# A change to a kernel

A Trainium2 kernel in raw Bass. Each change is traced through the code before it is run; then its result is given, and at the end why.

## The inputs

From the reference program:

~~~python
D_MODEL = 1024
BATCH = 1
SEQ = 256
DEPTH = 2
N_MIXERS = 3
D_PLE = 256
NORM_EPS = 1e-6
Q_BLOCK = 128
NEG_INF = -1e30
MLA_HEADS = 16
MLA_Q_RANK = 384
MLA_KV_RANK = 256
MLA_NOPE = 64
MLA_ROPE = 32
MLA_V = 64
ROPE_THETA = 10000.0
DIL_PATTERNS = ((128, 1), (512, 4), (2048, 16))
DIL_GROUPS = len(DIL_PATTERNS)
DIL_HEADS = 16
DIL_HEAD_DIM = 64
REL_BUCKETS = 32
REL_MAX_DIST = 2048
FOX_HEADS = 16
FOX_HEAD_DIM = 64
D_FF = -(-8 * D_MODEL // (3 * 256)) * 256
HEAD_DIM = 64
N_MIX_HEADS = D_MODEL // HEAD_DIM
CONV_WIDTH = D_MODEL // 4
CONV_GROUPS = CONV_WIDTH // HEAD_DIM
RET_HEADS = (N_MIX_HEADS - CONV_GROUPS) // 2
MOBA_HEADS = N_MIX_HEADS - CONV_GROUPS - RET_HEADS
RET_WIDTH = RET_HEADS * HEAD_DIM
MOBA_WIDTH = MOBA_HEADS * HEAD_DIM
IN_COLS = 4 * RET_WIDTH + 3 * MOBA_WIDTH + 3 * CONV_WIDTH
CONV_K = 3
RET_CHUNK = 128
MOBA_BLOCK = 256
MOBA_TOPK = 3
MOBA_Q_CHUNK = 16
REL_MAX_DIST_2 = 128
ROPE_BASE = 10000.0
DN_ALPHA = (2.0 * DEPTH) ** 0.25
def setup_inputs(seed=0):
    out = dict(first_inputs(seed))
    for name, value in second_inputs(seed + 1).items():
        if name != "x":
            out[name + "_2"] = value
    return out
def setup_inputs(seed=0):
    import zlib
    import numpy as np
    out = dict(_drawn_inputs(seed))
    spreads = {}
    factors = {'rel_bias_2': 4.709}
    for name, (base, spread) in spreads.items():
        noise = np.random.default_rng([zlib.crc32(name.encode()), seed]).standard_normal(out[name].shape)
        drawn = base * np.exp(spread * noise) if base else spread * noise
        out[name] = jnp.asarray(drawn.astype(out[name].dtype))
    for name, factor in factors.items():
        out[name] = (out[name] * factor).astype(out[name].dtype)
    return out
~~~

## The kernel

This version passes the check below. Parts that the changes do not touch are left out, as marked.

~~~python
from contextlib import ExitStack, contextmanager
import math
import numpy as np
import concourse.bass as bass
from concourse import mybir
F32 = mybir.dt.float32
F32R = mybir.dt.float32r
I32 = mybir.dt.int32
BF16 = mybir.dt.bfloat16
ALU = mybir.AluOpType
ACT = mybir.ActivationFunctionType
AX = mybir.AxisListType
P = 128
SEQ = 256
TB = SEQ // P
D = 1024
KT = D // P
D_FF = 2816
FT = D_FF // P
BANK = 512
W = 2048
SLOTS = 3
# ... lines 23 to 25 left out
MLA_GROUP = 4
MLA_STEPS = 16 // MLA_GROUP
DIL = ((128, 1), (512, 4), (2048, 16))
NG = len(DIL)
PAIRS = 8
HD = 64
RH = 6
RW = RH * HD
BUCKETS = 32
CAUSAL_W = P + 2 * P
SPAN = 3 * P
# ... lines 37 to 41 left out
PROJ_N, FFN_OUT_N = KT // 2, FT // 2
# ... lines 43 to 64 left out
FIRST = (C_TAIL0, C_TAIL1, C_L2 + len(MIX2_WIDTHS), C_L3 + len(MIX2_WIDTHS))
C_WO = FIRST
# ... lines 67 to 69 left out
C_PROJ = tuple(c + PROJ_N for c in C_GATE)
C_MIX = (C_MLA_A, C_DIL, C_L2, C_L3)
TURN_TILES = (8, 5, 8, 8, 8, 8, 8, 8, 3, 8, 8, 3, 8)
(T_MLA, T_MLA_C, T_FFN0, T_PLE0, T_DIL, T_FFN1, T_PLE1,
 T_MIX2, T_RET2, T_FFN2, T_MIX3, T_RET3, T_FFN3) = range(len(TURN_TILES))
# ... lines 75 to 81 stand in the diff
YS = (("wo", 0), ("out", 0), ("proj", 0), ("wo", 1), ("out", 1), ("proj", 1), ("wo", 2), ("out", 2), ("wo", 3), ("out", 3))
def turn_at(t):
    return TURN_AT.get(t, (4, 5, 6, 7))
def y_at(name, l):
    return Y_AT.get((name, l), (0, 2))
# ... lines 87 to 90 left out
def build(nc, x, pT, positions, inv_freq, gain_fm, shift_fm, gain_rows, onehot, rel_table, rel_table_2, causal, decay,
# ... lines 92 to 96 left out
    with ctx:
        def sb(name, shape, dt=F32, at=ctx):
            return at.enter_context(nc.sbuf_tensor(name, shape, dt))
        def sem(name):
            return ctx.enter_context(nc.semaphore(name))
# ... lines 102 to 108 left out
        ot_hi = sb("ot_hi", [P, KT, SEQ], F32R)
        ot_lo = sb("ot_lo", [P, KT, SEQ], F32R)
# ... lines 111 to 113 left out
        ident = sb("ident", [P, P])
        mask = sb("mask", [P, CAUSAL_W])
# ... lines 116 to 118 left out
        mconv = sb("mconv", [P, 2, 2, 3])
# ... lines 120 to 133 left out
        mean12 = sb("mean12", [P, 2 * RH])
        nmax = sb("nmax", [P, 2 * RH])
        rsum = sb("rsum", [P, 2 * RH])
        rinv = sb("rinv", [P, 2 * RH])
# ... lines 138 to 143 left out
        with ExitStack() as part:
# ... lines 145 to 158 left out
            prob0 = sb("prob0", [P, MLA_GROUP * CAUSAL_W], F32, part)
            probT0 = sb("probT0", [P, MLA_GROUP * 3, P], F32, part)
        with ExitStack() as part:
            dqk = sb("dqk", [P, 2, NG, 2, SEQ], F32, part)
            dv = sb("dv", [P, 2, TB, NG, 2, HD], F32, part)
            dbias = sb("dbias", [P, 2, 2, 3 * NG * P], F32, part)
            prob1 = sb("prob1", [P, 3 * NG * P], F32, part)
            probT1 = sb("probT1", [P, 3 * NG, P], F32, part)
            rb_dil = sb("rb_dil", [P, SEQ], F32, part)
        with ExitStack() as part:
            ret = sb("ret", [P, TB, 4 * RW], F32, part)
            rqk = sb("rqk", [P, RH, SEQ], F32, part)
            sc2 = sb("sc2", [P, RH, CAUSAL_W], F32, part)
            dec = sb("dec", [P, RH, CAUSAL_W], F32, part)
            mqk = sb("mqk", [P, RH // 2, 2, SEQ], F32, part)
# ... lines 174 to 182 stand in the diff
        unused = [s[:, :, :].rearrange("p a t -> p (a t)").bitcast(BF16)[:, 0:D] for s in staging]
        def table_of(tab, turns, t, kt):
            return tab[:, turns.index(t), kt:kt + 1]
        landed = [sem(f"landed{s}") for s in range(SLOTS)]
        hi_split = sem("hi_split")
        lo_split = sem("lo_split")
        chunk_used = sem("chunk_used")
# ... lines 190 to 201 left out
        mbias_in = sem("mbias_in")
        dec_in = sem("dec_in")
# ... lines 204 to 249 left out
        mqk_copied = sem("mqk_copied")
        mv_copied = sem("mv_copied")
        cv_copied = sem("cv_copied")
        ret_roped = sem("ret_roped")
        ret_turned = sem("ret_turned")
        rqk_ready = sem("rqk_ready")
        ret_scored = sem("ret_scored")
        ret_decayed = sem("ret_decayed")
        ret_summed = sem("ret_summed")
        m_scored = sem("m_scored")
        m_maxed = sem("m_maxed")
        m_exped = sem("m_exped")
        m_probs = sem("m_probs")
        m_turned = sem("m_turned")
        m_pt = sem("m_pt")
        m_summed = sem("m_summed")
        m_hi = sem("m_hi")
        m_ready = sem("m_ready")
        cv_ready = sem("cv_ready")
# ... lines 269 to 272 left out
        def _(sp):
            for tb in range(TB):
                sp.dma_start(h[:, tb, :], x[tb * P:(tb + 1) * P, :]).then_inc(x_in[tb], 16)
            def stream(name, at, u, i, per, first):
                c = at + u
                width = STAGE_WIDTHS[name][u]
                off = sum(STAGE_WIDTHS[name][:u])
                if c >= SLOTS:
                    sp.wait_ge(lo_split, c - SLOTS + 1 + per * i)
                src = weights[name][first, :, off:off + width]
                sp.dma_start(raw[:, c % SLOTS, 0:width], src).then_inc(landed[c % SLOTS], 16)
            at = 0
# ... lines 285 to 299 left out
        def _(pool):
            pool.dma_start(ident[:, :], identity).then_inc(ident_in, 16)
            for dst, src in ((gains[:, :, :], gain_fm), (shifts[:, :, :], shift_fm), (mask[:, :], causal), (fconv[:, :, :, :], ffn_conv), (mconv[:, :, :, :], mix_conv),
                             (rcos[:, :, :], ret_cos), (rsin[:, :, :], ret_sin), (inv_f[:, :], inv_freq),
                             (pos_i[:, :], positions)):
                pool.dma_start(dst, src).then_inc(const_in, 16)
# ... lines 306 to 310 left out
            def lo_part(c, turn):
                s = c % SLOTS
                pool.wait_ge(hi_split, c + 1 + turn * SLOTS)
                nc.gpsimd.tensor_tensor(w_lo[:, s, :], raw[:, s, :], w_hi[:, s, :].bitcast(F32),
                                        ALU.subtract).then_inc(lo_split, 1)
# ... lines 316 to 321 left out
        def _(pe):
            def mm(dst, lhsT, rhs, start, stop):
                return nc.tensor.matmul(dst, lhsT, rhs, start=start, stop=stop)
# ... lines 325 to 338 left out
            def arrive(t, kt):
                if t is not None and kt % 2 == 0:
                    pe.wait_ge(xt_ready, BANKS_BEFORE[t] + kt // 2 + 1)
            def rows_product(c, cols, kts, lhs, banks, first, last, more=0, t=None):
# ... lines 343 to 350 left out
                ins.then_inc(chunk_used, 1)
            def tiles_product(c, bank, more=0, t=None):
                hi, lo = chunk(c, 2 * P, more)
                for half in range(2):
                    f = slice(half * P, (half + 1) * P)
                    for kt in range(KT):
                        if half == 0:
                            arrive(t, kt)
# ... lines 359 to 373 stand in the diff
                        for nb in range(2):
                            mm(dst[nb], a_hi, lo[:, j, col[nb]], False, False)
                        for nb in range(2):
                            ins = mm(dst[nb], a_lo, hi[:, j, col[nb]], False, stop)
                    if y and m == n - 1 and tb == 0:
                        ins.then_inc(y0_ready, 1)
                ins.then_inc(chunk_used, 1)
            def turn(t, src, ready):
                for tb in range(TB):
                    ready(tb)
                    for kt in range(TURN_TILES[t]):
                        at = (kt % 2) * SEQ + tb * P
# ... lines 386 to 397 left out
            def ffn(l):
                def pair(u, i, t=None):
                    j = u
                    if u >= SLOTS:
                        pe.wait_ge(hidden_ready, l * FT + j - SLOTS + 1 + SLOTS * i)
# ... lines 403 to 411 left out
                        pair(SLOTS + u, i)
                for u in range(full * SLOTS, FT):
                    pair(u, 0)
                for m in range(FFN_OUT_N):
# ... lines 416 to 422 stand in the diff
            def ple(l, t):
                turn(t, h, block_ready(t))
                for m in range(PROJ_N):
                    arrive(t, 2 * m)
                    wide_chunk(C_GATE[l], m, PROJ_N, xt, (0, 2))
# ... lines 428 to 443 left out
            turn(T_MLA_C, a_rows, lambda tb: pe.wait_ge(a_copied, TB))
# ... lines 445 to 454 left out
            def mla_turn(step):
                pe.wait_ge(roped, step + 1)
                for n, qk in enumerate((q_rows, k_rows)):
                    for hh in range(MLA_GROUP):
                        for tb in range(TB):
                            bank, off = 3 + 2 * n + hh // 2, (hh % 2) * SEQ + tb * P
# ... lines 461 to 474 left out
            def mla_sum(step, bank_free):
# ... lines 476 to 478 left out
                for hh in range(MLA_GROUP):
                    rows = slice(64 * (hh % 2), 64 * (hh % 2) + 64)
                    off = (hh // 2) * SEQ
                    far = MLA_GROUP + 2 * hh
# ... lines 483 to 525 left out
            def d_scores(pair, par, hh):
# ... lines 527 to 529 left out
                rows = slice(64 * hh, 64 * hh + 64)
# ... lines 531 to 541 left out
            def d_values_sum(pair, par, hh, first=False):
# ... lines 543 to 545 left out
                rows = slice(64 * hh, 64 * hh + 64)
# ... lines 547 to 595 left out
            for l in (2, 3):
# ... lines 597 to 600 left out
                for b in range(3):
                    if b == 2:
                        pe.wait_ge(ret_copied, 3 * n + 1)
                    for half in range(2):
                        rows_product(c + 2 * b + half, BANK, range(4 * half, 4 * half + 4), xt,
                                     [psum[:, 2 * (b % 2) + tb, :] for tb in range(TB)], half == 0, half == 1, 0,
                                     t if b == 0 else None)
                for b in range(3):
                    tiles_product(c + 6 + b, 4 + b)
# ... lines 610 to 618 stand in the diff
                for f in range(RH):
                    for tb in range(TB):
# ... lines 621 to 668 stand in the diff
            def hi_part(c, more=0, turns=0):
                s = c % SLOTS
                act.wait_ge(landed[s], 16 * (c // SLOTS + 1) + 16 * turns)
                if c >= SLOTS:
                    act.wait_ge(chunk_used, c - SLOTS + 1 + more)
                nc.scalar.activation(w_hi[:, s, :], raw[:, s, :], ACT.Copy).then_inc(hi_split, 1)
            def ahead(c, more=0, turns=0):
                if c + 2 < CHUNKS:
                    hi_part(c + 2, more, turns)
            def turn_hi(t, dst):
                for b in range(TURN_BANKS[t]):
                    act.wait_ge(turned, BANKS_BEFORE[t] + b + 1)
                    kts = range(2 * b, min(2 * b + 2, TURN_TILES[t]))
                    bank = psum[:, turn_at(t)[b], :]
                    if t in SHIFTED:
                        if b >= 2:
                            act.wait_ge(xt_ready, BANKS_BEFORE[t] + b - 1)
                        for j, kt in enumerate(kts):
                            ins = nc.scalar.activation(staging[b % 2][:, j, :], bank[:, j * SEQ:(j + 1) * SEQ], ACT.Identity,
                                                       scale=table_of(gains, GAINED + SHIFTED, t, kt),
                                                       bias=table_of(shifts, SHIFTED, t, kt))
# ... lines 690 to 697 left out
            def squares(tb, src, col):
                nc.scalar.activation(unused[tb], src, ACT.Square, accum_out=stat[:, col:col + 1]).then_inc(squared, 1)
            def squares_y(y):
                for tb in range(TB):
                    if tb == 0:
                        act.wait_ge(y0_ready, YS.index(y) + 1)
                    else:
                        act.wait_ge(chunk_used, y_chunk(*y) + 1)
# ... lines 706 to 712 left out
            def load_gain(row, slot):
                act.dma_start(gbuf[:, slot, :], gain_rows[row:row + 1, :].to_broadcast([P, D])).then_inc(g_in[slot], 16)
            def ffn(l):
                func = ACT.Silu if l < 2 else ACT.Gelu
                def tile(u, i):
                    ahead(C_IN[l] + u, SLOTS * i, i)
                    act.wait_ge(conv_ready, l * FT + u + 1 + SLOTS * i)
                    nc.scalar.activation(gate[:, u % SLOTS, :], conv[:, u % SLOTS, :], func).then_inc(gate_ready, 1)
# ... lines 721 to 730 left out
            def load_norm(count):
                act.wait_ge(h_rows, count)
                for slot in range(2):
                    load_gain(4 + 2 * count + slot, slot)
            def ple(l, t):
# ... lines 736 to 738 left out
                act.wait_ge(chunk_used, C_PROJ[l])
# ... lines 740 to 753 left out
            nc.scalar.activation(p_hi[:, :, :, :], p_raw[:, :, :, :], ACT.Copy).then_inc(p_hi_ready, 1)
# ... lines 755 to 759 left out
            act.wait_ge(chunk_used, 3)
# ... lines 761 to 807 left out
            def mla_exp(step):
                act.wait_ge(maxed, step + 1)
                for m in range(2 * MLA_GROUP):
# ... lines 811 to 813 left out
                    ins = nc.scalar.activation(prob0[:, part], prob0[:, part], ACT.Exp, bias=nmax[:, m:m + 1],
                                               accum_out=rsum[:, m:m + 1])
# ... lines 816 to 855 left out
            def load_dbias(pair, slot):
                of_head = bias_tiles[0:NG * 16, :, :].rearrange("(g r) q k -> r q g k", g=NG)
                for hh in range(2):
                    src = of_head[pair * 2 + hh]
                    act.dma_start(dbias[:, slot, hh, 0:3 * P].rearrange("p (g k) -> p g k", g=NG),
                                  src[:, :, P:]).then_inc(dbias_in[slot], 16)
                    act.dma_start(dbias[:, slot, hh, 3 * P:].rearrange("p (g k) -> p g k", g=NG),
                                  src).then_inc(dbias_in[slot], 16)
            def d_chunk(u, pair0, more, turns):
                ahead(C_DIL + 6 * pair0 + u, 6 * more, turns)
            def d_copy(par, pair0, more):
                act.wait_ge(chunk_used, C_DIL + 6 * pair0 + 6 + 6 * more)
# ... lines 868 to 871 left out
            def d_exp(pair, hh):
                act.wait_ge(d_maxed, 2 * pair + hh + 1)
                for qb, part in enumerate((slice(0, 3 * P), slice(3 * P, 9 * P))):
                    ins = nc.scalar.activation(prob1[:, part], prob1[:, part], ACT.Exp, bias=nmax[:, qb:qb + 1],
                                               accum_out=rsum[:, qb:qb + 1])
                ins.then_inc(d_exped, 1)
            def d_pcopy(pair, hh):
                act.wait_ge(d_turned, 2 * pair + hh + 1)
                nc.scalar.activation(probT1[:, :, :].rearrange("p j q -> p (j q)"),
                                     flat[:, 5 * BANK:5 * BANK + 9 * P], ACT.Copy).then_inc(d_pt, 1)
            def d_out(pair):
                act.wait_ge(d_summed, pair + 1)
                nc.scalar.activation(ot_hi[:, bass.ds(pair, 1), :].rearrange("p j t -> p (j t)"), psum[:, 2, 0:SEQ],
                                     ACT.Copy).then_inc(d_hi, 1)
# ... lines 886 to 925 left out
            ple(1, T_PLE1)
            load_gain(5, 1)
            for l in (2, 3):
                n = l - 2
# ... lines 930 to 937 stand in the diff
                    ahead(c + 2 * b)
                    ahead(c + 2 * b + 1)
                    act.wait_ge(chunk_used, c + 2 * b + 2)
                    src = psum[:, 2 * (b % 2):2 * (b % 2) + 2, :]
                    if b < 2:
                        ins = nc.scalar.activation(ret[:, :, b * BANK:(b + 1) * BANK], src, ACT.Copy)
# ... lines 944 to 947 left out
                for b in range(3):
                    ahead(c + 6 + b)
                    act.wait_ge(chunk_used, c + 7 + b)
                    ins = nc.scalar.activation(mqk[:, b].rearrange("p a t -> p (a t)"), psum[:, 4 + b, :], ACT.Copy)
                ins.then_inc(mqk_copied, 1)
                for b in range(3):
                    ahead(c + 9 + b)
# ... lines 955 to 985 stand in the diff
        @block.vector
        def _(dve):
            v = nc.vector
            steps = [0, None, 0]
            def step(ins):
                steps[0] += 1
                ins.then_inc(dve_step, 1)
                dve.wait_ge(dve_step, steps[0] if steps[1] is None else steps[0] + steps[1] * steps[2])
# ... lines 994 to 1042 left out
            def add_rms_y(y, slot, load):
                dve.wait_ge(g_in[slot], 16 * load)
                for tb in range(TB):
# ... lines 1046 to 1048 left out
                    v.scalar_tensor_tensor(h[:, tb, :], t1[:, tb, :], rstd[:, 2 + tb:3 + tb], h[:, tb, :],
                                           ALU.mult, ALU.add).then_inc(rows_ready, 1)
            def turn_lo(t, hi, lo):
                for b in range(TURN_BANKS[t]):
                    dve.wait_ge(turned_hi, BANKS_BEFORE[t] + b + 1)
                    kts = range(2 * b, min(2 * b + 2, TURN_TILES[t]))
                    bank = psum[:, turn_at(t)[b], :]
# ... lines 1056 to 1068 left out
            def ffn(l):
                def tile(u, i):
                    bank = psum[:, 4 + u % SLOTS, :]
                    j = u if i is None else u + SLOTS * i
                    dve.wait_ge(chunk_used, C_IN[l] + j + 1)
                    if l < 2:
                        v.tensor_tensor(conv[:, u % SLOTS, :], bank[:, 0:SEQ], rb_ffn[:, :], ALU.mult).then_inc(conv_ready, 1)
                    else:
                        cw = [fconv[:, l - 2, j, k:k + 1] if i is None else fconv[:, l - 2, bass.ds(j, 1), k:k + 1].rearrange("p a k -> p (a k)")
                              for k in range(3)]
                        s = conv[:, u % SLOTS, :]
                        step(v.tensor_scalar(s, bank[:, 0:SEQ], cw[2], None, ALU.mult))
                        step(v.scalar_tensor_tensor(s[:, 1:], bank[:, 0:SEQ - 1], cw[1], s[:, 1:], ALU.mult, ALU.add))
                        v.scalar_tensor_tensor(s[:, 2:], bank[:, 0:SEQ - 2], cw[0], s[:, 2:], ALU.mult,
                                               ALU.add).then_inc(conv_ready, 1)
                    dve.wait_ge(gate_ready, l * FT + j + 1)
                    hi = ht_hi[:, j, :] if i is None else ht_hi[:, bass.ds(j, 1), :].rearrange("p a t -> p (a t)")
                    lo = ht_lo[:, j, :] if i is None else ht_lo[:, bass.ds(j, 1), :].rearrange("p a t -> p (a t)")
                    hid = conv[:, u % SLOTS, :]
                    if l < 2:
                        step(v.tensor_tensor(hid, bank[:, SEQ:2 * SEQ], rb_ffn[:, :], ALU.mult))
                        step(v.tensor_tensor(hid, hid, gate[:, u % SLOTS, :], ALU.mult))
                    else:
                        step(v.tensor_tensor(hid, gate[:, u % SLOTS, :], bank[:, SEQ:2 * SEQ], ALU.mult))
                    step(v.tensor_copy(hi, hid))
                    v.tensor_tensor(lo, hid, hi.bitcast(F32), ALU.subtract).then_inc(hidden_ready, 1)
# ... lines 1095 to 1100 left out
            def ple(l, t):
                turn_lo(t, xt_hi, xt_lo)
                for tb in range(TB):
# ... lines 1104 to 1106 left out
                    else:
                        dve.wait_ge(chunk_used, C_PROJ[l] + 1)
                    step(v.tensor_tensor(t1[:, tb, :], t1[:, tb, :], flat[:, (4 + 2 * tb) * BANK:(6 + 2 * tb) * BANK], ALU.mult))
                    v.tensor_tensor(h[:, tb, :], h[:, tb, :], t1[:, tb, :], ALU.add).then_inc(rows_ready, 1)
            def layer_norm(y, last=False):
                for tb in range(TB):
                    if tb == 0:
                        dve.wait_ge(y0_ready, YS.index(y) + 1)
                    else:
                        dve.wait_ge(chunk_used, y_chunk(*y) + 1)
# ... lines 1117 to 1166 left out
            v.tensor_scalar(ang[:, 1], ang[:, 2], -1.0, math.pi / 2, ALU.mult, ALU.add).then_inc(ang_ready, 1)
            dve.wait_ge(p_hi_ready, 1)
            v.tensor_tensor(p_lo[:, :, :, :], p_raw[:, :, :, :], p_hi[:, :, :, :].bitcast(F32),
                            ALU.subtract).then_inc(p_ready, 1)
# ... lines 1171 to 1173 left out
            rsqrt_of((6, 7), {6 + k: stat[:, TB + k:TB + k + 1] for k in range(TB)}, 1.0 / MLA_KV, RMS_EPS).then_inc(ra_ready, 1)
            turn_lo(T_MLA_C, xt_hi, xt_lo)
            dve.wait_ge(sincos, 1)
            half = ROPE // 2
            step(v.tensor_copy(k_rot[:, :, :], a_rows[:, :, MLA_Q + MLA_KV:]))
# ... lines 1179 to 1186 stand in the diff
                rotate(q_rows[:, :, :, NOPE:NOPE + half], q_rows[:, :, :, NOPE + half:],
                       cos_p[:, :, :].unsqueeze(2).to_broadcast(heads), sin_p[:, :, :].unsqueeze(2).to_broadcast(heads),
                       [rtmp[:, k] for k in range(4)]).then_inc(roped, 1)
            def mla_kT(at):
                dve.wait_ge(qk_turned, at + 1)
                v.tensor_copy(kT[:, :, :].rearrange("p h t -> p (h t)"), flat[0:MLA_HD, 5 * BANK:7 * BANK]).then_inc(k_ready, 1)
            def mla_values(at):
# ... lines 1194 to 1209 stand in the diff
            def mla_out(at):
                dve.wait_ge(o_hi, at + 1)
                v.tensor_tensor(ot_lo[:, bass.ds(2 * at, 2), :].rearrange("p j t -> p (j t)"), psum[:, 7, :],
                                ot_hi[:, bass.ds(2 * at, 2), :].rearrange("p j t -> p (j t)").bitcast(F32),
                                ALU.subtract).then_inc(ot_ready, 1)
# ... lines 1215 to 1238 left out
            def d_qk(u, par, pair):
                dve.wait_ge(chunk_used, C_DIL + 6 * pair + u + 1)
                v.tensor_tensor(dqk[:, par, u], psum[:, u % 2, :].rearrange("p (a t) -> p a t", a=2),
                                rb_dil[:, :].unsqueeze(1).to_broadcast([P, 2, SEQ]), ALU.mult).then_inc(dqk_copied, 1)
            def d_step(pair, par, loads, ahead=True):
                dve.wait_ge(dbias_in[par], 16 * 4 * loads)
                for hh in range(2):
                    bias = dbias[:, par, hh, :]
# ... lines 1247 to 1252 left out
                    v.tensor_reduce(nmax[:, 1:2], prob1[:, 3 * P:], AX.X, ALU.max, negate=True).then_inc(d_maxed, 1)
# ... lines 1254 to 1256 left out
                    v.tensor_scalar(prob1[:, 3 * P:], prob1[:, 3 * P:], rinv[:, 1:2], None, ALU.mult).then_inc(d_probs, 1)
# ... lines 1258 to 1262 left out
                v.tensor_tensor(ot_lo[:, sl, :].rearrange("p j t -> p (j t)"), psum[:, 2, 0:SEQ],
                                ot_hi[:, sl, :].rearrange("p j t -> p (j t)").bitcast(F32), ALU.subtract).then_inc(d_ready, 1)
# ... lines 1265 to 1278 left out
            for l in (2, 3):
# ... lines 1280 to 1285 left out
                for part in range(2):
# ... lines 1287 to 1289 left out
                    tmp = [t1[:, :, :].rearrange("p b f -> p (b f)")[:, k * size:(k + 1) * size]
                           .rearrange("p (b h d) -> p b h d", b=TB, h=RH) for k in range(4)]
                    ins = rotate(qk[:, :, :, 0:HD // 2], qk[:, :, :, HD // 2:],
                                 rcos[:, :, :].unsqueeze(2).to_broadcast(shape), rsin[:, :, :].unsqueeze(2).to_broadcast(shape), tmp)
# ... lines 1294 to 1325 stand in the diff
                rsqrt(2 * RH)
# ... lines 1327 to 1345 stand in the diff
                turn_lo(T_FFN[l], xt_hi, xt_lo)
                norm_after_turn(1 + 2 * n)
                ffn(l)
                if l == 2:
# ... lines 1350 to 1353 left out
STAGE_WIDTHS = {name: ws for name, _, ws in STAGES}
CONSTS = 9
def bucket_rows():
    d = (2 * P - 1 - np.arange(SPAN)).astype(np.int64)
    rows = np.zeros((BUCKETS + 1, NG + 1, SPAN), np.float32)
    for g in range(NG + 1):
        far = 2048 if g < NG else 128
# ... lines 1361 to 1370 left out
        rows[bucket[valid], g, np.nonzero(valid)[0]] = 1.0
        rows[BUCKETS, g, ~valid] = NEG
    return rows
def constants():
    q, k = np.arange(P)[:, None], np.arange(P)[None, :]
    tri = np.where(k <= q, 0.0, NEG).astype(np.float32)
    causal = np.concatenate([tri, np.zeros((P, P), np.float32), tri], axis=1)
# ... lines 1378 to 1384 stand in the diff
    inv_mla = (np.float32(10000.0) ** (-np.arange(ROPE // 2, dtype=np.float32) / np.float32(ROPE // 2))).astype(np.float32)
    return {
        "causal": causal, "decay": decay, "ret_cos": rows(np.cos(ang)), "ret_sin": rows(np.sin(ang)),
        "inv_freq": np.ascontiguousarray(np.broadcast_to(inv_mla, (P, ROPE // 2))),
        "onehot": bucket_rows(), "identity": np.eye(P, dtype=np.float32),
    }
def tile(w, kts, cols):
    t = w.reshape(-1, P, w.shape[1])[kts.start:kts.stop][:, :, cols]
    return t.transpose(1, 0, 2).reshape(P, -1)
# ... lines 1394 to 1397 left out
def wide(w):
    return [tile(w, range(k, k + 2), slice(0, D)) for k in range(0, w.shape[0] // P, 2)]
def paired(w, n, left, right, step=P):
    return [tile(w, range(0, KT), np.r_[left + j * step:left + j * step + P, right + j * step:right + j * step + P])
            for j in range(n)]
def by_three(w, cols):
    return [tile(w, r, cols) for r in (range(0, 3), range(3, 6), range(6, 8))]
def pack(a):
# ... lines 1406 to 1422 left out
    for i in range(PAIRS):
        at = lambda g, kind: (3 * g + kind) * D + i * P
        vcols = np.concatenate([np.arange(at(g, 2), at(g, 2) + P) for g in range(NG)])
        steps.append([paired(wd, 1, at(g, 0), at(g, 1))[0] for g in range(NG)] + by_three(wd, vcols))
    out["w_dil"] = steps
    for l in (2, 3):
        w = a["w_in_2"][l - 2]
# ... lines 1430 to 1438 stand in the diff
def kernel(**inputs):
    import concourse.bacc as bacc
    from concourse.bass_utils import run_bass_kernel_spmd
    a = {name: np.asarray(v) for name, v in inputs.items()}
# ... lines 1443 to 1465 left out
        return nc.dram_tensor(name, list(array.shape), mybir.dt.from_np(array.dtype), kind="ExternalInput").ap()
# ... lines 1467 to 1472 left out
~~~

## The check

Each version is built for the chip and then run in the instruction-level simulator with its race detector on. The run must end, and the outputs must be finite and agree with the reference within bounds. A version can fail by a data race, a semaphore race, a deadlock, NaN or inf, wrong values, a read of memory that it has not written, or a refusal by the build. The simulator fills memory that was never written with NaN and refuses most reads of bytes that still belong to an earlier tile. The race detector takes semaphore waits and drains, with what follows from them, as order. Queue order serves between TensorE's matmuls and transposes, except in the row-tile case below; on another engine it does not order a compute instruction's write after an earlier compute instruction's read, whatever the distance. It also counts as data races, when nothing orders them, two engines on one PSUM bank and 32-partition quadrant, reads included; two matmuls from different row tiles of one tiling mode into one bank and quadrant; and two Pool instructions in which different Q7 cores both read or both write the same 16 partitions, the cores being counted from each operand's start partition. A wait on an engine's compute instruction covers its earlier compute instructions. Most reads of SBUF or PSUM bytes last written under another tensor's name are refused, padding included.

## Change 1, to the kernel above

~~~diff
--- before.py
+++ after.py
@@ -75,7 +75,8 @@
 T_FFN = (T_FFN0, T_FFN1, T_FFN2, T_FFN3)
 TURN_BANKS = tuple((n + 1) // 2 for n in TURN_TILES)
 BANKS_BEFORE = tuple(sum(TURN_BANKS[:t]) for t in range(len(TURN_TILES)))
-TURN_AT = {T_MLA_C: (0, 1, 2), T_FFN0: (7, 0, 1, 2), T_DIL: (0, 1, 2, 3), T_FFN1: (5, 6, 7, 2), T_MIX2: (0, 1, 2, 3)}
+TURN_AT = {T_MLA_C: (0, 1, 2), T_FFN0: (7, 0, 1, 2), T_DIL: (0, 1, 2, 3), T_FFN1: (5, 6, 7, 2), T_MIX2: (0, 1, 2, 3),
+           T_RET2: (6, 7), T_RET3: (6, 7)}
 Y_AT = {("wo", 0): (3, 5), ("wo", 1): (0, 3)}
 GAINED = (T_MLA, T_MLA_C, T_FFN0, T_DIL, T_FFN1)
 SHIFTED = (T_FFN2, T_MIX3, T_FFN3)
@@ -174,9 +175,14 @@
             mvr = sb("mvr", [P, TB, RH, HD], F32, part)
             cv = sb("cv", [P, 3, 2, SEQ], F32, part)
             mbias = sb("mbias", [P, RH, CAUSAL_W], F32, part)
-        probT2 = ret[:, :, :].rearrange("p b f -> p (b f)")[:, 0:3 * RH * P].rearrange("p (j q) -> p j q", q=P)
+        probT2 = mbias[:, :, :].rearrange("p h k -> p (h k)").rearrange("p (j q) -> p j q", q=P)
+        def by_head(a, k):
+            return a.rearrange("p (h k) -> p h k", k=k)
         psum = ctx.enter_context(nc.psum_tensor("psum", [P, 8, BANK], F32))
         flat = psum[:, :, :].rearrange("p b n -> p (b n)")
+        logits = psum[:, 2:2 + RH, 0:CAUSAL_W]
+        near, far = slice(0, P), slice(P, CAUSAL_W)
+        probs_turned = flat[:, 8 * BANK - RH * CAUSAL_W:]
         def y_rows(y, tb):
             return flat[:, y_at(*y)[tb] * BANK:y_at(*y)[tb] * BANK + D]
         staging = (gate, conv)
@@ -359,15 +365,15 @@
                         ins = split_w(psum[:, bank, half * SEQ:(half + 1) * SEQ], hi[:, kt, f], lo[:, kt, f],
                                       xt_hi[:, kt, :], xt_lo[:, kt, :], kt == 0, kt == KT - 1)
                 ins.then_inc(chunk_used, 1)
-            def wide_chunk(c, m, n, lhs, at, y=False):
+            def wide_chunk(c, m, n, lhs, at, y=False, down=False):
                 hi, lo = chunk(c + m, D)
                 for tb in range(TB):
                     tok = slice(tb * P, (tb + 1) * P)
                     dst = [psum[:, at[tb] + nb, :] for nb in range(2)]
                     col = [slice(nb * BANK, (nb + 1) * BANK) for nb in range(2)]
                     for j in range(2):
-                        kt = 2 * m + j
-                        start, stop = kt == 0, kt == 2 * n - 1
+                        start, stop = m + j == 0, m == n - 1 and j == 1
+                        kt = 2 * (n - 1 - m if down else m) + j
                         a_hi, a_lo = lhs[0][:, kt, tok], lhs[1][:, kt, tok]
                         for nb in range(2):
                             mm(dst[nb], a_hi, hi[:, j, col[nb]], start, False)
@@ -416,7 +422,7 @@
                     pe.wait_ge(hidden_ready, l * FT + 2 * m + 2)
                     wide_chunk(C_OUT[l], m, FFN_OUT_N, (ht_hi, ht_lo), y_at("out", l), True)
             def wo(l, m):
-                wide_chunk(C_WO[l], m, PROJ_N, (ot_hi, ot_lo), y_at("wo", l), True)
+                wide_chunk(C_WO[l], m, PROJ_N, (ot_hi, ot_lo), y_at("wo", l), True, l >= 2)
             def tail(l):
                 turn(T_FFN[l], t1 if l >= 2 else h, block_ready(T_FFN[l]))
                 ffn(l)
@@ -610,9 +616,6 @@
                 pe.wait_ge(ret_copied, 3 * n + 2)
                 for b, kts in enumerate((range(0, 3), range(3, 6), range(6, 8))):
                     rows_product(c + 9 + b, RW, kts, xt, [psum[:, 2, 0:RW], psum[:, 3, 0:RW]], b == 0, b == 2)
-                pe.wait_ge(mqk_copied, n + 1)
-                for b in range(3):
-                    tiles_product(c + 12 + b, 4 + b)
                 pe.wait_ge(ret_roped, n + 1)
                 pe.wait_ge(ret_copied, 3 * n + 3)
                 pe.wait_ge(mv_copied, n + 1)
@@ -621,48 +624,57 @@
                         off = f * SEQ + tb * P
                         ins = nc.tensor.transpose(flat[:, off:off + P], ret[:, tb, f * P:(f + 1) * P], ident[:, :])
                 ins.then_inc(ret_turned, 1)
-                pe.wait_ge(rqk_ready, n + 1)
-                pe.wait_ge(cv_copied, n + 1)
+                pe.wait_ge(mqk_copied, n + 1)
+                for hh in (1, 2, 3, 4, 5, 0):
+                    if hh == 0:
+                        pe.wait_ge(rqk_ready, n + 1)
+                    rows = slice(64 * (hh % 2), 64 * (hh % 2) + 64)
+                    q, k = mqk[rows, hh // 2, 0, :], mqk[rows, hh // 2, 1, :]
+                    mm(logits[:, hh, near], q[:, 0:P], k[:, 0:P], True, True)
+                    ins = mm(logits[:, hh, far], q[:, P:SEQ], k, True, True)
+                ins.then_inc(m_scored, 1)
+                tiles_product(c + 12, 0)
+                pe.wait_ge(m_maxed, n + 1)
                 for hh in range(RH):
                     rows = slice(64 * (hh % 2), 64 * (hh % 2) + 64)
                     q, k = rqk[rows, hh // 2, :], rqk[rows, 3 + hh // 2, :]
-                    mm(psum[:, 2 + hh, 0:SEQ], k[:, 0:P], q, True, True)
-                    ins = mm(psum[:, 2 + hh, SEQ:CAUSAL_W], k[:, P:SEQ], q[:, P:SEQ], True, True)
+                    mm(logits[:, hh, near], k[:, P:SEQ], q[:, P:SEQ], True, True)
+                    ins = mm(logits[:, hh, far], k[:, 0:P], q, True, True)
                 ins.then_inc(ret_scored, 1)
+                tiles_product(c + 13, 1)
                 pe.wait_ge(ret_decayed, n + 1)
+                pe.wait_ge(cv_copied, 3 * n + 1)
                 for hh in range(RH):
                     o = slice(hh * HD, (hh + 1) * HD)
                     v = [ret[:, tb, 2 * RW + hh * HD:2 * RW + (hh + 1) * HD] for tb in range(TB)]
-                    mm(psum[:, 0, o], sc2[:, hh, 0:P], v[0], True, True)
-                    mm(psum[:, 1, o], sc2[:, hh, P:SEQ], v[0], True, False)
-                    ins = mm(psum[:, 1, o], sc2[:, hh, SEQ:CAUSAL_W], v[1], False, True)
+                    mm(psum[:, 0, o], dec[:, hh, far][:, 0:P], v[0], True, True)
+                    mm(psum[:, 2, o], dec[:, hh, far][:, P:SEQ], v[0], True, False)
+                    ins = mm(psum[:, 2, o], dec[:, hh, near], v[1], False, True)
                 ins.then_inc(ret_summed, 1)
-                for hh in range(RH):
-                    rows = slice(64 * (hh % 2), 64 * (hh % 2) + 64)
-                    q, k = mqk[rows, hh // 2, 0, :], mqk[rows, hh // 2, 1, :]
-                    mm(psum[:, 2 + hh, 0:P], q[:, 0:P], k[:, 0:P], True, True)
-                    ins = mm(psum[:, 2 + hh, P:CAUSAL_W], q[:, P:SEQ], k, True, True)
-                ins.then_inc(m_scored, 1)
                 pe.wait_ge(m_probs, n + 1)
                 for j in range(3 * RH):
-                    ins = nc.tensor.transpose(flat[:, 2 * BANK + j * P:2 * BANK + (j + 1) * P],
-                                              sc2[:, j // 3, (j % 3) * P:(j % 3 + 1) * P], ident[:, :])
+                    ins = nc.tensor.transpose(probs_turned[:, j * P:(j + 1) * P], sc2[:, j // 3, (j % 3) * P:(j % 3 + 1) * P], ident[:, :])
                 ins.then_inc(m_turned, 1)
+                pe.wait_ge(cv_copied, 3 * n + 2)
+                tiles_product(c + 14, 1)
                 pe.wait_ge(m_pt, n + 1)
                 for hh in range(RH):
                     rows = slice(64 * (hh % 2), 64 * (hh % 2) + 64)
-                    off = (hh // 2) * SEQ
+                    off = 4 * BANK + (hh // 2) * SEQ
                     mm(flat[rows, off:off + P], mvr[:, 0, hh, :], probT2[:, 3 * hh, :], True, True)
                     mm(flat[rows, off + P:off + SEQ], mvr[:, 0, hh, :], probT2[:, 3 * hh + 1, :], True, False)
                     ins = mm(flat[rows, off + P:off + SEQ], mvr[:, 1, hh, :], probT2[:, 3 * hh + 2, :], False, True)
                 ins.then_inc(m_summed, 1)
                 t = (T_RET2, T_RET3)[n]
                 turn(t, t1, block_ready(t))
+                pe.wait_ge(cv_copied, 3 * n + 3)
+                pe.wait_ge(cv_ready, n + 1)
+                wo(l, 0)
+                pe.wait_ge(m_ready, n + 1)
+                wo(l, 1)
                 pe.wait_ge(xt_ready, BANKS_BEFORE[t] + TURN_BANKS[t])
-                pe.wait_ge(m_ready, n + 1)
-                pe.wait_ge(cv_ready, n + 1)
-                for m in range(PROJ_N):
-                    wo(l, m)
+                wo(l, 2)
+                wo(l, 3)
                 tail(l)
         @block.scalar
         def _(act):
@@ -930,8 +942,8 @@
                 c = C_MIX[l]
                 act.wait_ge(rows_ready, rows_of((T_MIX2, T_MIX3)[n]) + TB)
                 m_src = bias_tiles[NG * 16:, :, :].rearrange("h q k -> q h k")
-                act.dma_start(mbias[:, :, 0:P], m_src[:, :, P:2 * P]).then_inc(mbias_in, 16)
-                act.dma_start(mbias[:, :, P:], m_src).then_inc(mbias_in, 16)
+                act.dma_start(mbias[:, :, near], m_src[:, :, P:2 * P]).then_inc(mbias_in, 16)
+                act.dma_start(mbias[:, :, far], m_src).then_inc(mbias_in, 16)
                 act.dma_start(dec[:, :, :], decay).then_inc(dec_in, 16)
                 turn_hi((T_MIX2, T_MIX3)[n], xt_hi)
                 for b in range(3):
@@ -955,31 +967,34 @@
                 act.wait_ge(chunk_used, c + 12)
                 nc.scalar.activation(mvr[:, :, :, :].rearrange("p b h d -> p b (h d)"), psum[:, 2:4, 0:RW],
                                      ACT.Copy).then_inc(mv_copied, 1)
-                for b in range(3):
-                    ahead(c + 12 + b)
-                    act.wait_ge(chunk_used, c + 13 + b)
-                    ins = nc.scalar.activation(cv[:, b].rearrange("p f t -> p (f t)"), psum[:, 4 + b, :], ACT.Copy)
-                ins.then_inc(cv_copied, 1)
-                if n == 1:
-                    load_norm(2)
                 act.wait_ge(ret_turned, n + 1)
                 nc.scalar.activation(rqk[:, :, :].rearrange("p f t -> p (f t)"), flat[:, 0:RH * SEQ],
                                      ACT.Copy).then_inc(rqk_ready, 1)
+                ahead(c + 12)
                 act.wait_ge(m_maxed, n + 1)
-                for hh in range(RH):
-                    for qb, part in enumerate((slice(0, P), slice(P, CAUSAL_W))):
-                        m = qb * RH + hh
-                        ins = nc.scalar.activation(sc2[:, hh, part], sc2[:, hh, part], ACT.Exp,
-                                                   bias=nmax[:, m:m + 1], accum_out=rsum[:, m:m + 1])
+                for m in range(2 * RH):
+                    part = sc2[:, m % RH, near if m < RH else far]
+                    ins = nc.scalar.activation(part, part, ACT.Exp, bias=nmax[:, m:m + 1], accum_out=rsum[:, m:m + 1])
                 ins.then_inc(m_exped, 1)
+                def cv_copy(b, bank):
+                    act.wait_ge(chunk_used, c + 13 + b)
+                    nc.scalar.activation(cv[:, b].rearrange("p f t -> p (f t)"), psum[:, bank, :],
+                                         ACT.Copy).then_inc(cv_copied, 1)
+                cv_copy(0, 0)
+                ahead(c + 13)
+                cv_copy(1, 1)
+                ahead(c + 14)
+                if n == 1:
+                    load_norm(2)
                 act.wait_ge(m_turned, n + 1)
-                nc.scalar.activation(probT2.rearrange("p j q -> p (j q)"), flat[:, 2 * BANK:2 * BANK + 3 * RH * P],
-                                     ACT.Copy).then_inc(m_pt, 1)
+                nc.scalar.activation(probT2.rearrange("p j q -> p (j q)"), probs_turned, ACT.Copy).then_inc(m_pt, 1)
+                cv_copy(2, 1)
+                ahead(C_WO[l])
                 act.wait_ge(m_summed, n + 1)
-                nc.scalar.activation(ot_hi[:, 3:6, :].rearrange("p j t -> p (j t)"), flat[:, 0:3 * SEQ],
+                nc.scalar.activation(ot_hi[:, 3:6, :].rearrange("p j t -> p (j t)"), flat[:, 4 * BANK:4 * BANK + 3 * SEQ],
                                      ACT.Copy).then_inc(m_hi, 1)
                 turn_hi((T_RET2, T_RET3)[n], ot_hi)
-                for m in range(PROJ_N):
+                for m in range(1, PROJ_N):
                     ahead(C_WO[l] + m)
                 turn_hi(T_FFN[l], xt_hi)
                 ffn(l)
@@ -1179,8 +1194,7 @@
             step(rotate(k_rot[:, :, 0:half], k_rot[:, :, half:], cos_p[:, :, :], sin_p[:, :, :],
                         [rtmp[:, k, :, 0, :] for k in range(4)]))
             v.tensor_copy(k_rows[:, :, :, NOPE:], k_rot[:, :, :].unsqueeze(2).to_broadcast([P, TB, MLA_GROUP, ROPE]))
-            near, far = slice(0, MLA_GROUP * P), slice(MLA_GROUP * P, MLA_GROUP * CAUSAL_W)
-            by_head = lambda a, k: a.rearrange("p (h k) -> p h k", k=k)
+            near4, far4 = slice(0, MLA_GROUP * P), slice(MLA_GROUP * P, MLA_GROUP * CAUSAL_W)
             def mla_rope(at):
                 heads = [P, TB, MLA_GROUP, half]
                 dve.wait_ge(heads_copied, at + 1)
@@ -1194,16 +1208,16 @@
                 v.tensor_copy(v_rows[:, :, :, :], v_next[:, :, :, :]).then_inc(v_ready, 1)
             def mla_softmax(at):
                 dve.wait_ge(scored, at + 1)
-                for part, src, msk, k in ((near, psum[:, 0, :], mask[:, 0:P], P), (far, flat[:, BANK:3 * BANK], mask[:, P:], SEQ)):
+                for part, src, msk, k in ((near4, psum[:, 0, :], mask[:, 0:P], P), (far4, flat[:, BANK:3 * BANK], mask[:, P:], SEQ)):
                     ins = v.scalar_tensor_tensor(by_head(prob0[:, part], k), by_head(src, k), MLA_HD ** -0.5,
                                                  msk.unsqueeze(1).to_broadcast([P, MLA_GROUP, k]), ALU.mult, ALU.add)
                 step(ins)
-                v.tensor_reduce(nmax[:, 0:MLA_GROUP], by_head(prob0[:, near], P), AX.X, ALU.max, negate=True)
-                v.tensor_reduce(nmax[:, MLA_GROUP:2 * MLA_GROUP], by_head(prob0[:, far], SEQ), AX.X, ALU.max,
+                v.tensor_reduce(nmax[:, 0:MLA_GROUP], by_head(prob0[:, near4], P), AX.X, ALU.max, negate=True)
+                v.tensor_reduce(nmax[:, MLA_GROUP:2 * MLA_GROUP], by_head(prob0[:, far4], SEQ), AX.X, ALU.max,
                                 negate=True).then_inc(maxed, 1)
                 dve.wait_ge(exped, at + 1)
                 step(v.reciprocal(rinv[:, 0:2 * MLA_GROUP], rsum[:, 0:2 * MLA_GROUP]))
-                for n, (part, k) in enumerate(((near, P), (far, SEQ))):
+                for n, (part, k) in enumerate(((near4, P), (far4, SEQ))):
                     inv = rinv[:, n * MLA_GROUP:(n + 1) * MLA_GROUP].unsqueeze(2).to_broadcast([P, MLA_GROUP, k])
                     ins = v.tensor_tensor(by_head(prob0[:, part], k), by_head(prob0[:, part], k), inv, ALU.mult)
                 ins.then_inc(probs_ready, 1)
@@ -1294,32 +1308,47 @@
                     if part == 0:
                         step(ins)
                 ins.then_inc(ret_roped, 1)
-                dve.wait_ge(cv_copied, n + 1)
-                prod, acc = cv[:, 1], cv[:, 2]
-                step(v.tensor_tensor(prod, cv[:, 1], cv[:, 2], ALU.mult))
-                for f in range(2):
-                    step(v.tensor_scalar(acc[:, f, :], prod[:, f, :], mconv[:, n, f, 2:3], None, ALU.mult))
-                    step(v.scalar_tensor_tensor(acc[:, f, 1:], prod[:, f, 0:SEQ - 1], mconv[:, n, f, 1:2], acc[:, f, 1:],
-                                                ALU.mult, ALU.add))
-                    step(v.scalar_tensor_tensor(acc[:, f, 2:], prod[:, f, 0:SEQ - 2], mconv[:, n, f, 0:1], acc[:, f, 2:],
-                                                ALU.mult, ALU.add))
-                step(v.tensor_tensor(acc, acc, cv[:, 0], ALU.mult))
-                step(v.tensor_copy(ot_hi[:, 6:8, :], acc))
-                v.tensor_tensor(ot_lo[:, 6:8, :], acc, ot_hi[:, 6:8, :].bitcast(F32), ALU.subtract).then_inc(cv_ready, 1)
+                dve.wait_ge(mbias_in, 32 * (n + 1))
+                dve.wait_ge(m_scored, n + 1)
+                step(v.scalar_tensor_tensor(sc2[:, :, :], logits, HD ** -0.5, mbias[:, :, :], ALU.mult, ALU.add))
+                v.tensor_reduce(nmax[:, 0:RH], sc2[:, :, near], AX.X, ALU.max, negate=True)
+                v.tensor_reduce(nmax[:, RH:], sc2[:, :, far], AX.X, ALU.max, negate=True).then_inc(m_maxed, 1)
                 dve.wait_ge(dec_in, 16 * (n + 1))
                 dve.wait_ge(ret_scored, n + 1)
-                v.tensor_tensor(sc2[:, :, :], psum[:, 2:2 + RH, 0:CAUSAL_W], dec[:, :, :], ALU.mult).then_inc(ret_decayed, 1)
+                v.tensor_tensor(dec[:, :, :], logits, dec[:, :, :], ALU.mult).then_inc(ret_decayed, 1)
+                dve.wait_ge(m_exped, n + 1)
+                step(v.reciprocal(rinv[:, :], rsum[:, :]))
+                for part, k, inv in ((near, P, rinv[:, 0:RH]), (far, SEQ, rinv[:, RH:])):
+                    ins = v.tensor_tensor(sc2[:, :, part], sc2[:, :, part],
+                                          inv.unsqueeze(2).to_broadcast([P, RH, k]), ALU.mult)
+                ins.then_inc(m_probs, 1)
+                dve.wait_ge(cv_copied, 3 * n + 2)
+                prod, acc = cv[:, 0], cv[:, 1]
+                step(v.tensor_tensor(prod, cv[:, 0], cv[:, 1], ALU.mult))
+                for k, op in ((2, None), (1, 1), (0, 2)):
+                    for f in range(2):
+                        if op is None:
+                            ins = v.tensor_scalar(acc[:, f, :], prod[:, f, :], mconv[:, n, f, k:k + 1], None, ALU.mult)
+                        else:
+                            ins = v.scalar_tensor_tensor(acc[:, f, op:], prod[:, f, 0:SEQ - op], mconv[:, n, f, k:k + 1],
+                                                         acc[:, f, op:], ALU.mult, ALU.add)
+                    step(ins)
                 dve.wait_ge(ret_summed, n + 1)
-                heads = [P, 2 * RH, HD]
                 rows = t1[:, :, 0:RW]
                 sq = t1[:, :, RW:2 * RW]
                 per_head = lambda a: a.rearrange("p b (h d) -> p b h d", d=HD)
                 spread = lambda s: s.rearrange("p (b h) -> p b h", b=TB).unsqueeze(3).to_broadcast([P, TB, RH, HD])
                 pairs = lambda s: s.rearrange("p (b h) -> p b h", b=TB)
-                o_rows = psum[:, 0:2, 0:RW].rearrange("p b (h d) -> p b h d", d=HD)
-                step(v.tensor_reduce(pairs(mean12[:, :]), o_rows, AX.X, ALU.add))
+                one = lambda a: a.rearrange("p (h d) -> p h d", d=HD)
+                o_rows = [one(psum[:, 2 * tb, 0:RW]) for tb in range(TB)]
+                for tb in range(TB):
+                    ins = v.tensor_reduce(mean12[:, tb * RH:(tb + 1) * RH], o_rows[tb], AX.X, ALU.add)
+                step(ins)
                 step(v.tensor_scalar(mean12[:, :], mean12[:, :], 1.0 / HD, None, ALU.mult))
-                step(v.tensor_tensor(per_head(rows), o_rows, spread(mean12[:, :]), ALU.subtract))
+                for tb in range(TB):
+                    mean = mean12[:, tb * RH:(tb + 1) * RH].unsqueeze(2).to_broadcast([P, RH, HD])
+                    ins = v.tensor_tensor(one(rows[:, tb]), o_rows[tb], mean, ALU.subtract)
+                step(ins)
                 step(v.tensor_tensor(sq, rows, rows, ALU.mult))
                 step(v.tensor_reduce(pairs(var[:, :]), per_head(sq), AX.X, ALU.add))
                 step(v.tensor_scalar(var[:, :], var[:, :], 1.0 / HD, LN_EPS, ALU.mult, ALU.add))
@@ -1327,19 +1356,12 @@
                 step(v.tensor_tensor(per_head(rows), per_head(rows), spread(rstd[:, :]), ALU.mult))
                 for tb in range(TB):
                     v.tensor_tensor(rows[:, tb], rows[:, tb], ret[:, tb, 3 * RW:], ALU.mult).then_inc(rows_ready, 1)
-                dve.wait_ge(mbias_in, 32 * (n + 1))
-                dve.wait_ge(m_scored, n + 1)
-                step(v.scalar_tensor_tensor(sc2[:, :, :], psum[:, 2:2 + RH, 0:CAUSAL_W], HD ** -0.5, mbias[:, :, :],
-                                            ALU.mult, ALU.add))
-                step(v.tensor_reduce(nmax[:, 0:RH], sc2[:, :, 0:P], AX.X, ALU.max, negate=True))
-                v.tensor_reduce(nmax[:, RH:], sc2[:, :, P:], AX.X, ALU.max, negate=True).then_inc(m_maxed, 1)
-                dve.wait_ge(m_exped, n + 1)
-                step(v.reciprocal(rinv[:, :], rsum[:, :]))
-                step(v.tensor_tensor(sc2[:, :, 0:P], sc2[:, :, 0:P], rinv[:, 0:RH].unsqueeze(2).to_broadcast([P, RH, P]), ALU.mult))
-                v.tensor_tensor(sc2[:, :, P:], sc2[:, :, P:], rinv[:, RH:].unsqueeze(2).to_broadcast([P, RH, SEQ]),
-                                ALU.mult).then_inc(m_probs, 1)
+                dve.wait_ge(cv_copied, 3 * n + 3)
+                step(v.tensor_tensor(acc, acc, cv[:, 2], ALU.mult))
+                step(v.tensor_copy(ot_hi[:, 6:8, :], acc))
+                v.tensor_tensor(ot_lo[:, 6:8, :], acc, ot_hi[:, 6:8, :].bitcast(F32), ALU.subtract).then_inc(cv_ready, 1)
                 dve.wait_ge(m_hi, n + 1)
-                v.tensor_tensor(ot_lo[:, 3:6, :].rearrange("p j t -> p (j t)"), flat[:, 0:3 * SEQ],
+                v.tensor_tensor(ot_lo[:, 3:6, :].rearrange("p j t -> p (j t)"), flat[:, 4 * BANK:4 * BANK + 3 * SEQ],
                                 ot_hi[:, 3:6, :].rearrange("p j t -> p (j t)").bitcast(F32), ALU.subtract).then_inc(m_ready, 1)
                 turn_lo((T_RET2, T_RET3)[n], ot_hi, ot_lo)
                 layer_norm(("wo", l))
@@ -1378,7 +1400,7 @@
     gamma = 1.0 - 2.0 ** (-5.0 - np.arange(RH, dtype=np.float64))
     key, query = np.arange(P)[:, None, None], np.arange(SEQ)[None, None, :]
     far = np.where(query >= key, gamma[None, :, None] ** np.maximum(query - key, 0), 0.0)
-    decay = (np.concatenate([far, far[:, :, 0:P]], axis=2) * HD ** -0.5).astype(np.float32)
+    decay = (np.concatenate([far[:, :, 0:P], far], axis=2) * HD ** -0.5).astype(np.float32)
     inv = (np.float32(10000.0) ** (-np.arange(0, HD, 2, dtype=np.float32) / np.float32(HD))).astype(np.float32)
     ang = (np.arange(SEQ, dtype=np.float32)[:, None] * inv[None, :]).astype(np.float32)
     rows = lambda t: np.ascontiguousarray(t.astype(np.float32).reshape(TB, P, HD // 2).transpose(1, 0, 2))
@@ -1430,9 +1452,9 @@
         mq, cb = 4 * RW, 7 * RW
         chunks = [tile(w, range(4 * hf, 4 * hf + 4), slice(b * BANK, (b + 1) * BANK)) for b in range(3) for hf in range(2)]
         chunks += paired(w, 3, mq, mq + RW) + by_three(w, slice(mq + 2 * RW, mq + 3 * RW))
-        chunks += [tile(w, range(0, KT), slice(cb + b * 2 * P, cb + (b + 1) * 2 * P)) for b in range(3)]
+        chunks += [tile(w, range(0, KT), slice(cb + b * 2 * P, cb + (b + 1) * 2 * P)) for b in (1, 2, 0)]
         out[f"w_mix{l}"] = [chunks]
-        rest = wide(a["w_out_2"][l - 2]) + paired(a["w_up_2"][l - 2], FT, 0, D_FF) + wide(a["w_down_2"][l - 2])
+        rest = wide(a["w_out_2"][l - 2])[::-1] + paired(a["w_up_2"][l - 2], FT, 0, D_FF) + wide(a["w_down_2"][l - 2])
         out[f"w_tail{l}"] = threes(rest)
         out[f"w_tail{l}b"] = [rest[len(rest) // 3 * 3:]]
     return {name: np.stack([np.concatenate(it, axis=1) for it in its]) for name, its in out.items()}
~~~

### Trace

1. Hunks in order.
 - `TURN_AT` puts T_RET2/T_RET3 in banks 6, 7.
 - `probT2` becomes a view of `mbias` instead of `ret`; `logits`, `near`, `far`, `by_head`, `probs_turned` are defined.
 - `wide_chunk` gains `down`; `wo` uses it for l >= 2.
 - PE reorders the mixer: MoBA scores first, the three conv products spread over banks 0, 1, 1, retention sums in banks 0 and 2, MoBA outputs in banks 4-5, `wo` interleaved with waits.
 - ACT: mbias halves by name, `cv_copied` raised three times per layer, `load_norm` and `ahead` moved.
 - DVE: near4/far4 renaming; softmax before retention; decay in place in `dec`; conv split; per-bank group norm.
 - Host: decay order, conv column order (1, 2, 0), reversed `wide(w_out_2)`.

2. Shapes. `mbias` holds 6*384 = 2304 elements = 18*128, so the `probT2` view fits and keeps the tensor name `mbias`. `probs_turned` starts at 4096 - 2304 = 1792, bank 3 column 256, and runs to the end of bank 7; each 128-column transpose stays in a bank.

3. Can MoBA scores overwrite unread PSUM? Heads 1..5 go to banks 3..7, head 0 to bank 2. Before them PE waited `mv_copied` (banks 2-3) and `mqk_copied` (banks 4-6). Meanwhile ACT reads `flat[:, 0:RH * SEQ]`, 1536 columns, banks 0-2. Head 0 comes last, behind `pe.wait_ge(rqk_ready, n + 1)`. Bank 7's turn readers preceded the `xt_ready` waits in `arrive`. Closed.

4. Row tiles: each head has its own bank, and the later retention scores use the same rows `64 * (hh % 2)` for the same bank. No bank gets two row tiles of the K=64 mode.

5. `tiles_product(c + 12, 0)` writes bank 0 after `rqk_ready`. Retention scores rewrite banks 2-7 after `m_maxed`; DVE's read of `logits` precedes that increment and is stepped. `tiles_product(c + 13, 1)` writes bank 1, read last by the rqk copy. Ordered.

6. Retention sums: bank 0 is free after `cv_copied` >= 3n+1, raised by `cv_copy(0, 0)`; bank 2 after `ret_decayed`. ACT may be reading bank 1 then, another bank. Heads restart `first_mm` in a bank, but each accumulation closes before the next head starts, so cleared bits cost no data; the Trainium skill's PSUM page states that only bits are cleared.

7. Retention arithmetic. `near` holds key block 1 by query block 1, `far` key block 0 by all queries. Host decay is `[far[:, :, 0:P], far]`; block 1 by block 1 has the same distances as block 0 by block 0. The sums give row block 0 = far[0:128] v0, block 1 = far[128:256] v0 + near v1. Correct.

8. MoBA. ACT index m < 6 takes `near` of head m, m >= 6 takes `far` of head m-6, matching `nmax[:, 0:RH]` and `nmax[:, RH:]`. PE transposes after `m_probs`, which DVE raises after `ret_decayed`'s read, so banks 3-7 are free. ACT overwrites `mbias` after `m_maxed` and `m_turned`, later than DVE's only read of the bias. At n = 1 the bias DMA is issued by ACT after it waited `m_summed` of n = 0, past PE's last `probT2` read. `dec` likewise: PE's retention sums precede `m_turned`.

9. `tiles_product(c + 14, 1)` waits `cv_copied` >= 3n+2. MoBA outputs in banks 4-5 follow `m_pt`, after ACT's read of banks 3-7. DVE then reads banks 0 and 2 only. The turn writes banks 6-7, also past `m_pt`. ACT's m_hi read and DVE's later read of banks 4-5 are ordered by `m_hi`.

10. Does `wo` meet live banks? It uses (0, 2), so banks 0-3. Bank 1: `cv_copied` >= 3n+3. Bank 3: `m_pt`. Banks 0 and 2: the turn's `block_ready` awaits both normalised row blocks, after DVE's reads. No conflict; turn readers sit in banks 6-7.

11. `down`: m = 0..3 gives kt pairs (6,7), (4,5), (2,3), (0,1), matching the reversed weight list. Conv tiles 6-7 await `cv_ready`, tiles 4-5 `m_ready`, tiles 2-3 and 0-1 the turn's `xt_ready`. Start is m+j == 0 only, stop m == 3 and j == 1; other callers unchanged.

12. Chunk bookkeeping and deadlock. `ahead(c+9+b)` has split c+11..c+13. `ahead(c+12)`, `(c+13)`, `(c+14)`, `(C_WO)` split c+14..c+17, needing chunk_used c+12, c+13, c+14, c+15, each awaited by or before the preceding `cv_copy`. The loop `range(1, PROJ_N)` adds c+18..c+20, so none is skipped or repeated. The ACT `cv_copy(2, 1)` wait is met by the PE product that comes before PE waits `m_pt`'s consumer; ACT raised `m_pt` first. DVE's `cv_copied` 3n+2 needs only c+13, which PE finished before `ret_decayed`. PE's c+18 split waits on chunk c+15, already behind wo(l, 0). No cycle.

13. Conv values. New cv[0], cv[1], cv[2] are old blocks 1, 2, 0. prod = cv0*cv1, acc = cv1 after the step; taps (2, none), (1, 1), (0, 2) match the old shifts; the final factor cv[2] is old block 0. Each tap pair touches separate f, and the step waits on the second, covering the first.

14. DVE hazards: `dec` in place is elementwise; the per-bank reductions are stepped together before `mean12` is scaled, and both subtractions before `sq`. One PSUM input per instruction. Could renaming break a closure? MLA's `far = MLA_GROUP + 2 * hh` is local to `mla_sum`, and MLA softmax uses near4/far4 throughout. `load_norm(2)` now comes later and waits only on `h_rows`, before DVE's final norm needs it.

15. Weighing: the riskiest access is `wo(l, 0)` writing bank 1 and bank 3 while other engines finish; `pe.wait_ge(cv_copied, 3 * n + 3)` and `m_pt` close it. The reuse of `mbias` closes through `m_maxed` and `m_turned`. No fault remains in the printed lines, so the forecast is a pass.

Verdict before the run: it passes the check (chance of passing: 88 in 100).

### Result

The version passed the check.

## Why change 1 passed

A near version failed with a data race:

~~~text
PsumBankConflict: PSUM bank conflict (core 0): PE WRITE(psum) and the earlier PE WRITE(psum) both use PSUM bank 3, partitions 0-31, and nothing orders them: the earlier instruction is PE instruction #5929 and engine PE is only synchronized with PE instructions through #5916. PSUM collision: two Tensor Engine matmuls from different row tiles (stationary operands at SBUF partitions 0 and 64, tiling mode 64x128) write the same PSUM bank quadrant (partitions 0-127 and 0-127) without ordering. The PE array runs different row tiles of one tiling mode concurrently; on trn2 this is NRT error 1004 (PSUM_COLLISION) at 4 or more fp32 columns per matmul and silently wrong sums at 1-2 columns.
[cut]
~~~

From that version to this one (the hunks that bear on the fault; 7 others are left out):

~~~diff
--- before.py
+++ after.py
@@ -170,22 +170,18 @@
             ret = sb("ret", [P, TB, 4 * RW], F32, part)
             rqk = sb("rqk", [P, RH, SEQ], F32, part)
-            sc2 = sb("sc2", [P, RH * CAUSAL_W], F32, part)
-            dec = sb("dec", [P, RH * CAUSAL_W], F32, part)
+            sc2 = sb("sc2", [P, RH, CAUSAL_W], F32, part)
+            dec = sb("dec", [P, RH, CAUSAL_W], F32, part)
             mqk = sb("mqk", [P, RH // 2, 2, SEQ], F32, part)
             mvr = sb("mvr", [P, TB, RH, HD], F32, part)
             cv = sb("cv", [P, 3, 2, SEQ], F32, part)
-            mbias = sb("mbias", [P, RH * CAUSAL_W], F32, part)
-        probT2 = mbias[:, :].rearrange("p (j q) -> p j q", q=P)
-        near, far = slice(0, RH * P), slice(RH * P, RH * CAUSAL_W)
-        LOGITS = 8 * BANK - RH * CAUSAL_W
+            mbias = sb("mbias", [P, RH, CAUSAL_W], F32, part)
+        probT2 = mbias[:, :, :].rearrange("p h k -> p (h k)").rearrange("p (j q) -> p j q", q=P)
         def by_head(a, k):
             return a.rearrange("p (h k) -> p h k", k=k)
-        def near_of(a, hh):
-            return a[:, hh * P:(hh + 1) * P]
-        def far_of(a, hh):
-            return a[:, RH * P + hh * SEQ:RH * P + (hh + 1) * SEQ]
         psum = ctx.enter_context(nc.psum_tensor("psum", [P, 8, BANK], F32))
         flat = psum[:, :, :].rearrange("p b n -> p (b n)")
-        logits = flat[:, LOGITS:]
+        logits = psum[:, 2:2 + RH, 0:CAUSAL_W]
+        near, far = slice(0, P), slice(P, CAUSAL_W)
+        probs_turned = flat[:, 8 * BANK - RH * CAUSAL_W:]
         def y_rows(y, tb):
             return flat[:, y_at(*y)[tb] * BANK:y_at(*y)[tb] * BANK + D]
@@ -630,20 +626,21 @@
                 ins.then_inc(ret_turned, 1)
                 pe.wait_ge(mqk_copied, n + 1)
-                for hh in range(RH):
+                for hh in (1, 2, 3, 4, 5, 0):
+                    if hh == 0:
+                        pe.wait_ge(rqk_ready, n + 1)
                     rows = slice(64 * (hh % 2), 64 * (hh % 2) + 64)
                     q, k = mqk[rows, hh // 2, 0, :], mqk[rows, hh // 2, 1, :]
-                    mm(near_of(logits, hh), q[:, 0:P], k[:, 0:P], True, True)
-                    ins = mm(far_of(logits, hh), q[:, P:SEQ], k, True, True)
+                    mm(logits[:, hh, near], q[:, 0:P], k[:, 0:P], True, True)
+                    ins = mm(logits[:, hh, far], q[:, P:SEQ], k, True, True)
                 ins.then_inc(m_scored, 1)
-                pe.wait_ge(rqk_ready, n + 1)
-                tiles_product(c + 12, 2)
+                tiles_product(c + 12, 0)
                 pe.wait_ge(m_maxed, n + 1)
                 for hh in range(RH):
                     rows = slice(64 * (hh % 2), 64 * (hh % 2) + 64)
                     q, k = rqk[rows, hh // 2, :], rqk[rows, 3 + hh // 2, :]
-                    mm(near_of(logits, hh), k[:, P:SEQ], q[:, P:SEQ], True, True)
-                    ins = mm(far_of(logits, hh), k[:, 0:P], q, True, True)
+                    mm(logits[:, hh, near], k[:, P:SEQ], q[:, P:SEQ], True, True)
+                    ins = mm(logits[:, hh, far], k[:, 0:P], q, True, True)
                 ins.then_inc(ret_scored, 1)
-                tiles_product(c + 13, 0)
+                tiles_product(c + 13, 1)
                 pe.wait_ge(ret_decayed, n + 1)
                 pe.wait_ge(cv_copied, 3 * n + 1)
~~~

The easiest place to break was the pair of score loops. With `rows = slice(64 * (hh % 2), 64 * (hh % 2) + 64)`, even heads use the row tile at partition 0 and odd heads the one at 64. The line that keeps this right is `logits = psum[:, 2:2 + RH, 0:CAUSAL_W]`: head hh fills 384 of the 512 columns of bank 2+hh, so no two heads share a bank. The MoBA and retention loops use the same row parity for a given bank.

The near version packed all heads into one flat run starting at column 1792, that is bank 3, column 256. `near_of(logits, hh)` put head 0 at bank 3 columns 256-383 and head 1 at 384-511, from partitions 0 and 64. That matches the message: bank 3, stationary operands at 0 and 64, tiling mode 64x128. Both loops did this; the message does not say which one it met, likely the MoBA loop, which comes first. The far blocks of heads 0 and 1 also shared bank 5 (not run).

The deciding rule is in the check and the message. The Trainium skill's PSUM page agrees: row tiles of one tiling mode must not write one bank and quadrant at the same time. The remaining packed user, `probs_turned`, takes full 128-row transposes, so it does not split into row tiles.

On a chip. No chip run of this version is shown, and a pass in the simulator leaves that open.

The trace in hindsight. The forecast was right. Step 4 decided it: one bank per head, with the same row parity in both loops, which is exactly what the near version lacked. Step 15 ranked `wo(l, 0)` as the riskiest access instead, so the decisive risk was closed but not recognised as the largest.

A false step: step 12, "needs only c+13". `cv_copied` at 3n+2 also needs ACT to pass its `m_maxed` wait and the waits inside `ahead(c + 13)`, which splits chunk c+15. All of these are met earlier, so no cycle follows. Step 12 also wrongly gives the c+18 split to PE: it is ACT's `hi_part`, and it waits for `wo(l, 0)`, which itself uses chunk c+15. Step 14 is wrong to name the final norm: what `load_norm(2)` loads is used by `norm_after_turn(1 + 2 * n)` of layer 3.

Steps 3, 10 and 14 rested partly on left-out lines: earlier bank 7 readers, `block_ready`, and the timing of the gain load in `load_norm(2)`. The result settles these for the simulator.

To carry over. When per-head matmuls alternate between row tiles at partitions 0 and 64, work out each head's PSUM bank from the packed column offset: heads of different row tiles of one tiling mode must not share a bank and quadrant without ordering.
